# One transformer layer with latent attention, windowed attention and gated FFN

A Trainium2 kernel in raw Bass, and a series of changes to it. Each change is traced through the code, then its result is given.

Each engine runs its own block of instructions, and counting semaphores order them. Weights stream through the two-slot `ring`; ACT copies each unit into `wHi` as F32R, the vector engine subtracts it into `wLo`, and `mm3` forms three products (high by high, high by low, low by high) in PSUM, with `w_used` counting finished units. A norm group is squared by ACT into `sq`, summed over partitions by a PE matmul with ones, rooted by ACT, then inverted and scaled by the vector engine. Groups with a `split` pass each scaled tile through a two-slot `tmp`, from which ACT writes the high part and the vector engine the low part; the others are scaled in place. The 25-tile buffer `big` holds `uT` and `QT` and is overlaid at other times by tensors such as `cqHi`, `hidHi` and the cache pages.

## The inputs

The reference program's inputs, by name, type and shape:

~~~text
x_prompt: float32 [1, 512, 1024]
x_sample: float32 [8, 4, 1024]
cache_latent: float32 [1, 160, 128, 256]
cache_krope: float32 [1, 160, 128, 32]
cache_swa_k: float32 [1, 8, 2048, 8, 64]
cache_swa_v: float32 [1, 8, 2048, 8, 64]
page_table: int32 [8, 16]
p_prompt: float32 [1, 1, 512, 256]
p_sample: float32 [1, 8, 4, 256]
g_attn: float32 [1, 1024]
w_in: float32 [1, 1024, 2592]
g_qa: float32 [1, 768]
w_qb: float32 [1, 768, 768]
g_kva: float32 [1, 256]
w_kvb: float32 [1, 256, 1024]
g_qn: float32 [1, 64]
g_qr: float32 [1, 32]
g_kn: float32 [1, 64]
g_kr: float32 [1, 32]
g_qs: float32 [1, 64]
g_ks: float32 [1, 64]
g_oa: float32 [1, 512]
g_ob: float32 [1, 512]
w_o: float32 [1, 1024, 1024]
g_ffn: float32 [1, 1024]
w_gate: float32 [1, 1024, 2816]
w_up: float32 [1, 1024, 2816]
w_down: float32 [1, 2816, 1024]
g_ple: float32 [1, 1024]
w_ple_gate: float32 [1, 1024, 1024]
b_ple_gate: float32 [1, 1024]
w_ple_proj: float32 [1, 256, 1024]
~~~

## The kernel

This version passes the check below. Parts that the changes do not touch are left out, as marked.

~~~python
from contextlib import ExitStack
import concourse.bass as bass
from concourse import mybir
F32 = mybir.dt.float32
F32R = mybir.dt.float32r
I32 = mybir.dt.int32
ACT = mybir.ActivationFunctionType
ALU = mybir.AluOpType
AX = mybir.AxisListType
ADD_ALL = bass.bass_isa.ReduceOp.add
MAX_ALL = bass.bass_isa.ReduceOp.max
P = 128
D = 1024
KD = D // P
NP_ = 512
NB, NQ = 8, 4
NS = NB * NQ
T = NP_ + NS
HT = T // 2
H = 8
NOPE, ROPE, HQ = 64, 32, 96
QL, KVL = 768, 256
KQ, KC = QL // P, KVL // P
DFF = 2816
KF = DFF // P
HD = 64
HP = H // 2
PAST, PAGE = 2048, 128
NPG = PAST // PAGE
POOL = 160
PLE = 256
EPS = 1e-6
NEG = -1e30
SC_A = HQ ** -0.5
SC_B = HD ** -0.5
NIN = 21
NU = 17
U_CQ, U_LAT, U_KR, U_QS, U_KS = 0, 6, 8, 9, 13
HALVES = (12, 10)
SLOT = HALVES[0] * P
REC = 512
STR = (PAST - REC) // 16
NKW = 896 + NS
LOOP_LINKS = 9
NT_W = 9
PR = 8
C_ONE, C_B64, C_B96, C_RS, C_RQ, C_ID = (i * P for i in range(6))
C_MA = 6 * P
C_MB = C_MA + 512
C_CS = C_MB + 512
C_SS = C_CS + T
C_CQ = C_SS + T
C_SQ = C_CQ + T
C_MN = C_SQ + T
C_MW = C_MN + NB * 32
C_MX = C_MW + 896
NC_ = C_MX + NB * 32
G_ATT, G_FFN, G_PLE, B_PLE, G_QA, G_KVA, G_Q, G_K, G_QS, G_KS, G_OA, G_OB, G_EPS, NG = (
    0, 8, 16, 24, 32, 38, 40, 41, 42, 43, 44, 48, 52, 53)
W_IN, W_QB = 0, NIN
W_O = W_QB + H
W_GU = W_O + KD
W_DN = W_GU + 2 * HALVES[0]
W_GU2 = W_DN + KD
W_DN2 = W_GU2 + 2 * HALVES[1]
W_PL = W_DN2 + KD
def build(nc, x, cst, gains, win, wqb, wk, wv, wkt, wo, wgu, wdn, wdn2, wpl, plt, pgt, pgk, pgl, ck, cv, pt,
          y, o_lat, o_kr, o_ks, o_vs, o_ck, o_cv):
    with ExitStack() as ctx:
        place = [-(-nc.sbuf_base // 32) * 32]
        def at(name, shape, off, dt=F32):
            return nc.alloc_sbuf_tensor_at(name, shape, dt, offset=off)
        def room(cols):
            off = place[0]
            place[0] = off + -(-cols * 4 // 32) * 32
            assert place[0] <= nc.sbuf_usable_end, place[0]
            return off
        def sb(name, shape, dt=F32):
            n = 1
            for x in shape[1:]:
                n *= x
            return at(name, shape, room(n), dt)
        def sem(name):
            return ctx.enter_context(nc.semaphore(name))
        hT = sb("hT", [P, KD, T])
        o_a, o_b, o_big = room(KD * T), room(KD * T), room(25 * T)
        aT = at("aT", [P, KD, T], o_a)
        aHi = at("aHi", [P, KD, T], o_a, F32R)
        aLo = at("aLo", [P, KD, T], o_b, F32R)
        big = at("big", [P, 25 * T], o_big)
        uT = big[:, 0:NU * T].rearrange("p (t n) -> p t n", n=T)
        QT = big[:, NU * T:].rearrange("p (t n) -> p t n", n=T)
        cqHi = at("cqHi", [P, KQ, T], o_big, F32R)
        hidHi = at("hidHi", [P, HALVES[0], T], o_big, F32R)
        hidLo = at("hidLo", [P, HALVES[0], T], o_big + HALVES[0] * T * 4, F32R)
        plHi = at("plHi", [P, 2, T], o_big, F32R)
        plLo = at("plLo", [P, 2, T], o_big + 2 * T * 4, F32R)
        pgT = big[:, 0:PR * 256].rearrange("p (s n) -> p s n", s=PR)
        pgR = big[:, PR * 256:PR * 384].rearrange("p (s n) -> p s n", s=PR)
        cK = big[:, NU * T:NU * T + HP * 896].rearrange("p (c n) -> p c n", c=HP)
        kv1 = at("kv1", [P, H * T], o_b)
        KT = kv1[:, :].rearrange("p (t n) -> p t n", n=T)
        pgL = kv1[:, 0:NPG * KVL].rearrange("p (t n) -> p t n", n=KVL)
        kv2 = sb("kv2", [P, 8 * 512])
        vA = kv2[:, 0:2048].rearrange("p (t n) -> p t n", n=512)
        vB = kv2[:, 2048:4096].rearrange("p (t n) -> p t n", n=512)
        wkT = kv2[0:NOPE, 0:2048].rearrange("p (h n) -> p h n", h=H)
        cVr = kv2[:, 0:2048].rearrange("p (j n) -> p j n", j=4)
# ... lines 109 to 116 left out
        C = sb("C", [P, NC_])
        G = sb("G", [P, NG])
# ... lines 119 to 121 left out
        R = sb("R", [P, 2, T])
# ... lines 123 to 127 left out
        S = sq[:, :, :].rearrange("p a n -> p (a n)")[:, 0:544].rearrange("p (t c) -> p t c", c=32)
        E = sq[:, :, :].rearrange("p a n -> p (a n)")[:, 544:1088].rearrange("p (t c) -> p t c", c=32)
# ... lines 130 to 145 left out
        ssq = sb("ssq", [P, P])
        rkN = sb("rkN", [NS, H])
        sN = sb("sN", [NS, 32])
        mx = sb("mx", [P, 32])
        mxa = sb("mxa", [P, 32])
        es = sb("es", [P, 32])
        st = sb("st", [P, 16])
        ptab = sb("ptab", [1, NB * NPG], I32)
        ps = [ctx.enter_context(nc.psum_tensor(f"ps{i}", [P, 2, 512], F32)) for i in range(4)]
        s_c, s_c2, s_x, s_g, s_wk, s_wkt, s_plt, s_pt = (sem(n) for n in (
            "const_in", "tables_in", "x_in", "gains_in", "wkv_in", "wkt_in", "plt_in", "ptab_in"))
        w_in_ = [sem(f"w_in{i}") for i in range(2)]
        w_hi, w_lo = sem("w_hi"), sem("w_lo")
        n_tmp, n_hi, n_lo = sem("norm_tmp"), sem("norm_hi"), sem("norm_lo")
        h_tmp, h_hi, h_lo, pl_hi, pl_lo = (sem(n) for n in ("hid_tmp", "hid_hi", "hid_lo", "plt_hi", "plt_lo"))
        w_used = sem("unit_done")
        n_sq, n_squ, n_rt, n_out, n_rot, n_nc, n_rope = (sem(n) for n in (
            "norm_sq", "norm_summed", "norm_root", "norm_out", "rot_mm", "rope_cos", "rope_out"))
        vs_mm, vs_ev, in_ev, qb_ev, k_mm, k_ev, v_mm, v_ev = (sem(n) for n in (
            "vs_mm", "vs_ev", "in_ev", "qb_ev", "k_mm", "k_ev", "v_mm", "v_ev"))
        kr_b, tn_mm, tn_ev, kn_sq, kn_ss = (sem(n) for n in (
            "krope_spread", "latnew_mm", "latnew_ev", "knew_sq", "knew_ssq"))
        a_s, a_sm, a_e, a_p, a_t, a_tc, a_pv, a_o, a_nm = (sem(n) for n in (
            "att_scores", "att_max", "att_exp", "att_probs", "att_turned", "att_turned_sb", "att_pv", "att_out",
            "att_negmax"))
        dve = sem("dve_chain")
        p_set, p_qg, p_ab, p_all = (sem(n) for n in ("prep_zero", "prep_qg", "prep_absorb_mm", "prep_all"))
        q_st, k_raw, k_sq, k_ss, r_used, m_sc, m_cp, w_sc = (sem(n) for n in (
            "queries_staged", "kraw_mm", "kraw_sq", "kraw_ssq", "page_used", "mla_scores", "mla_scores_cp",
            "swa_scores"))
        k_rt, m_mx, m_ar, m_sub, m_e, m_es, m_pv, m_o = (sem(n) for n in (
# ... lines 177 to 181 left out
        pl_in, ck_in, cv_in = sem("pages_in"), sem("ck_in"), sem("cv_in")
        passed, passed_v, passed_t = sem("pool_passed"), sem("dve_passed"), sem("pe_passed")
        oa_mm, oa_ev = sem("oa_mm"), sem("oa_ev")
        wo_ev, gu_act, pl_act, pl_mul = (sem(n) for n in ("wo_ev", "silu", "ple_gate", "ple_gated"))
        gu_ev, dn_ev, pl_ev = ([sem(f"{n}{j}") for j in range(2)] for n in ("gateup_ev", "down_ev", "ple_ev"))
        out_c, out_s, out_y = sem("copies_out"), sem("states_out"), sem("y_out")
        def cm(off, rows=slice(0, P), n=P):
            return C[rows, off:off + n]
        FULL, LO, MID = slice(0, P), slice(0, HQ), slice(NOPE, HQ)
        groups = []
        def group(tiles, rows, ones, n, gain, w=T, rope=None, split=None):
            groups.append(dict(src=tiles, dst=tiles, rows=rows, ones=ones, n=n, gain=gain, w=w, rope=rope, split=split))
            return len(groups) - 1
        a_split = (aHi, aLo)
        g_x = group([hT[:, k, :] for k in range(KD)], FULL, cm(C_ONE), D, G_ATT, split=a_split)
        g_cq = group([uT[:, k, :] for k in range(KQ)], FULL, cm(C_ONE), QL, G_QA, split=(cqHi, aLo))
        g_lat = group([uT[:, U_LAT + k, :] for k in range(KC)], FULL, cm(C_ONE), KVL, G_KVA)
        g_kr = group([uT[MID, U_KR, :]], MID, C[MID, C_B96 + NOPE:C_B96 + HQ], ROPE, G_K, rope=(C_RQ, C_CQ, C_SQ))
        g_qs = [group([uT[:, U_QS + i, :]], FULL, cm(C_B64), HD, G_QS, rope=(C_RS, C_CS, C_SS)) for i in range(HP)]
        g_ks = [group([uT[:, U_KS + i, :]], FULL, cm(C_B64), HD, G_KS, rope=(C_RS, C_CS, C_SS)) for i in range(HP)]
        g_qh = [group([QT[LO, h, :]], LO, C[LO, C_B96:C_B96 + HQ], None, G_Q, rope=(C_RQ, C_CQ, C_SQ)) for h in range(H)]
        LOW = slice(0, NOPE)
        g_kh = [group([KT[LOW, h, 0:NP_]], LOW, C[LOW, C_B96:C_B96 + NOPE], NOPE, G_K, w=NP_) for h in range(H)]
        g_oa = group([aT[:, k, :] for k in range(HP)], FULL, cm(C_ONE), H * HD, G_OA, split=a_split)
        g_ob = group([aT[:, HP + k, :] for k in range(HP)], FULL, cm(C_ONE), H * HD, G_OB, split=(aHi[:, HP:KD, :], aLo[:, HP:KD, :]))
        g_f = group([hT[:, k, :] for k in range(KD)], FULL, cm(C_ONE), D, G_FFN, split=a_split)
        g_p = group([hT[:, k, :] for k in range(KD)], FULL, cm(C_ONE), D, G_PLE, split=a_split)
        tiles_before = [sum(len(g["src"]) for g in groups[:i]) for i in range(len(groups) + 1)]
        ropes_before = [sum(g["rope"] is not None for g in groups[:i]) for i in range(len(groups) + 1)]
        splits_before = [sum(len(g["src"]) for g in groups[:i] if g["split"]) for i in range(len(groups) + 1)]
        def norm_squares(g):
            q = groups[g]
            rows, w = q["rows"], q["w"]
            for j, src in enumerate(q["src"]):
                k = tiles_before[g] + j
                if k >= 2:
                    nc.scalar.wait_ge(n_squ, k - 1)
                nc.scalar.activation(sq[rows, k % 2, 0:w], src, ACT.Square).then_inc(n_sq, 1)
        def norm_root(g):
            q = groups[g]
            rows, w = q["rows"], q["w"]
            nc.scalar.wait_ge(n_squ, tiles_before[g + 1])
            if g >= 2:
                nc.scalar.wait_ge(n_out, g - 1)
            scale = 1.0 / q["n"] if rows == FULL else 1.0
            nc.scalar.activation(R[rows, g % 2, 0:w].rearrange("p (a n) -> p a n", a=2),
                                 ps[2 + g % 2][rows, :, 0:w // 2], ACT.Sqrt, scale=scale,
                                 bias=G[rows, G_EPS:G_EPS + 1]).then_inc(n_rt, 1)
        def act_hi(g):
            q = groups[g]
            for j in range(len(q["src"])):
                k = splits_before[g] + j
                nc.scalar.wait_ge(n_tmp, k + 1)
                nc.scalar.activation(q["split"][0][:, j, :], tmp[:, k % 2, :], ACT.Copy).then_inc(n_hi, 1)
        def act_norms(gs, between=None):
            norm_squares(gs[0])
            for i, g in enumerate(gs):
                if i + 1 < len(gs):
                    norm_squares(gs[i + 1])
                norm_root(g)
                if between and i == 0:
                    between()
                if groups[g]["split"]:
                    act_hi(g)
        def dve_lo(g, j):
            q = groups[g]
            k = splits_before[g] + j
            nc.vector.wait_ge(n_hi, k + 1)
            nc.vector.tensor_tensor(q["split"][1][:, j, :], tmp[:, k % 2, :], q["split"][0][:, j, :].bitcast(F32),
                                    ALU.subtract).then_inc(n_lo, 1)
        def act_weight(u, width, i=0):
            nc.scalar.wait_ge(w_in_[u % 2], i * 8 + 16 * (u // 2 + 1))
            if u >= 2:
                nc.scalar.wait_ge(w_used, i + (u - 1))
            nc.scalar.activation(wHi[:, u % 2, 0:width], ring[:, u % 2, 0:width], ACT.Copy).then_inc(w_hi, 1)
        def dve_weight(u, width, i=0):
            nc.vector.wait_ge(w_hi, i + (u + 1))
            nc.vector.tensor_tensor(wLo[:, u % 2, 0:width], ring[:, u % 2, 0:width], wHi[:, u % 2, 0:width].bitcast(F32),
                                    ALU.subtract).then_inc(w_lo, 1)
        def pe_norm(g):
            q = groups[g]
            rows, hw = q["rows"], q["w"] // 2
            if g >= 2:
                nc.tensor.wait_ge(n_rt, g - 1)
            for j in range(len(q["src"])):
                k = tiles_before[g] + j
                nc.tensor.wait_ge(n_sq, k + 1)
                for a in range(2):
                    last = nc.tensor.matmul(ps[2 + g % 2][rows, a, 0:hw], q["ones"], sq[rows, k % 2, a * hw:(a + 1) * hw],
                                            start=(j == 0), stop=(j == len(q["src"]) - 1))
                last.then_inc(n_squ, 1)
        def pe_rot(g):
            q = groups[g]
            rows, w, i = q["rows"], q["w"], ropes_before[g]
            nc.tensor.wait_ge(n_out, g + 1)
            if i >= 1:
                nc.tensor.wait_ge(n_rope, i)
            for a in range(2):
                last = nc.tensor.matmul(ps[1][rows, a, 0:HT], C[rows, q["rope"][0] + rows.start:q["rope"][0] + rows.stop],
                                        q["dst"][0][:, a * HT:(a + 1) * HT], start=True, stop=True)
            last.then_inc(n_rot, 1)
        def pe_norms(gs):
            for i, g in enumerate(gs):
                pe_norm(g)
                if i and groups[gs[i - 1]]["rope"]:
                    pe_rot(gs[i - 1])
            if groups[gs[-1]]["rope"]:
                pe_rot(gs[-1])
        def pool_cos(g):
            q = groups[g]
            rows, i = q["rows"], ropes_before[g]
            nc.gpsimd.wait_ge(n_out, g + 1)
            if i >= 1:
                nc.gpsimd.wait_ge(n_rope, i)
            nc.gpsimd.tensor_tensor(tmp[rows, 0, :], q["dst"][0], C[rows, q["rope"][1]:q["rope"][1] + T],
                                    ALU.mult).then_inc(n_nc, 1)
        chain = dict(base=0, n=0)
        def link(ins):
            chain["n"] += 1
            ins.then_inc(dve, 1)
            nc.vector.wait_ge(dve, chain["base"] + chain["n"])
        def dve_scale(g, between=None):
            q = groups[g]
            rows, w = q["rows"], q["w"]
            nc.vector.wait_ge(n_rt, g + 1)
            link(nc.vector.reciprocal(R[rows, g % 2, 0:w], R[rows, g % 2, 0:w]))
            for j, (src, dst) in enumerate(zip(q["src"], q["dst"])):
                gc = q["gain"] + (j if len(q["src"]) > 1 else 0)
                if q["split"]:
                    k = splits_before[g] + j
                    if k >= 2:
                        nc.vector.wait_ge(n_lo, k - 1)
                    nc.vector.scalar_tensor_tensor(out=tmp[:, k % 2, :], in0=src, scalar=G[rows, gc:gc + 1], in1=R[rows, g % 2, 0:w],
                                                   op0=ALU.mult, op1=ALU.mult).then_inc(n_tmp, 1)
                    if j == 1 and between:
                        between()
                    if j >= 1:
                        dve_lo(g, j - 1)
                    continue
                last = nc.vector.scalar_tensor_tensor(out=dst, in0=src, scalar=G[rows, gc:gc + 1], in1=R[rows, g % 2, 0:w],
                                                      op0=ALU.mult, op1=ALU.mult)
            if q["split"]:
                dve_lo(g, len(q["src"]) - 1)
                nc.vector.wait_ge(n_lo, splits_before[g + 1])
                nc.vector.sem_inc(n_out, 1)
            else:
                last.then_inc(n_out, 1)
        def dve_rope(g):
            q = groups[g]
            rows, i = q["rows"], ropes_before[g]
            nc.vector.wait_ge(n_rot, i + 1)
            link(nc.vector.tensor_tensor(tmp[rows, 1, :].rearrange("p (a n) -> p a n", a=2), ps[1][rows, :, 0:HT],
                                         C[rows, q["rope"][2]:q["rope"][2] + T].rearrange("p (a n) -> p a n", a=2),
                                         ALU.mult))
            nc.vector.wait_ge(n_nc, i + 1)
            nc.vector.tensor_tensor(q["dst"][0], tmp[rows, 0, :], tmp[rows, 1, :], ALU.add).then_inc(n_rope, 1)
        def dve_norms(gs):
            for i, g in enumerate(gs):
                dve_scale(g)
                if i and groups[gs[i - 1]]["rope"]:
                    dve_rope(gs[i - 1])
            if groups[gs[-1]]["rope"]:
                dve_rope(gs[-1])
        RUN1 = [g_cq, g_lat, g_kr]
        RUN2 = g_qs + g_ks
        RUN3 = g_qh + g_kh
        def mm3(u, cols, pair, rows, x, i=0, k0=0, nk=KD, kw=P, step=0, first=True, last=True):
            if i is not None:
                nc.tensor.wait_ge(w_lo, i + (u + 1))
            hi, lo = wHi[:, u % 2, :], wLo[:, u % 2, :]
            for k in range(nk):
                if step:
                    nc.tensor.wait_ge(n_lo, step + k)
                c = slice((k0 + k) * kw, (k0 + k) * kw + cols)
                for z, (w, xx) in enumerate(((hi, x[0]), (hi, x[1]), (lo, x[0]))):
                    for a in range(2):
                        ins = nc.tensor.matmul(pair[rows, a, 0:HT], w[:, c], xx[:, k, a * HT:(a + 1) * HT],
                                               start=(first and k == 0 and z == 0), stop=(last and k == nk - 1 and z == 2))
            return ins
        def sp_weight(u, src, i=0):
            if u >= 2:
                nc.sync.wait_ge(w_lo, i + (u - 1))
            nc.sync.dma_start(ring[:, u % 2, 0:src.shape[-1]], src).then_inc(w_in_[u % 2], 16)
        def sp_weight_loop(u0, n, src):
            pairs = src.rearrange("(f j) p n -> j f p n", j=2)
            with nc.sync.Fori(0, n // 2) as f:
                for j in range(2):
                    sp_weight(u0 + j, pairs[j, bass.ds(f, 1), :, :].rearrange("a p n -> p (a n)"), f * 2)
        units = [(h, i) for h in range(2 * H) for i in range(4)]
        def heads(h):
            if h < H:
                return QT[LO, h, :], KT[LO, h, :], vA
            r = slice((h % 2) * HD, (h % 2) * HD + HD)
            c = (h - H) // 2
            return uT[r, U_QS + c, :], uT[r, U_KS + c, :], vB
        W_WIDE, QB_WIDE, PL_WIDE = KD * P, KQ * HQ, (KD + 2) * P
        DN_WIDE = tuple(n * P for n in HALVES)
# ... lines 379 to 401 left out
                def load_page_T(t):
                    src = bass.ds(page[t], 1)
                    sp.dma_start(pgT[:, t % PR, :], pgt[src, :, :].rearrange("a p n -> p (a n)")).then_inc(pg_in[t % PR], 16)
                    sp.dma_start(pgR[MID, t % PR, :], pgk[src, :, :].rearrange("a p n -> p (a n)")).then_inc(pg_in[t % PR], 16)
# ... lines 406 to 437 left out
        def _(pool):
            HALF = (PAST - NQ) // 2
            def copy_k(b, z):
                c = slice(2 * z, 2 * z + 2)
                pool.dma_start(o_ck[b, c].rearrange("c p n -> (c p n)").rearrange("(a n) -> a n", a=32),
                               ck[b, c].rearrange("c p n -> (c p n)").rearrange("(a n) -> a n", a=32)).then_inc(out_c, 16)
            def copy_v(b, z):
                pool.dma_start(o_cv[b, z * HALF:(z + 1) * HALF, :],
                               cv[b, NQ + z * HALF:NQ + (z + 1) * HALF, :]).then_inc(out_c, 16)
            for k in range(8):
                pool.wait_ge(w_used, 2 * k + 1)
                copy_k(k // 2, k % 2)
            pool.wait_ge(s_c2, 16)
# ... lines 451 to 455 left out
            pool.wait_ge(n_rope, 1 + len(RUN2))
            pool.dma_start(o_lat, uT[:, U_LAT:U_LAT + KC, :]).then_inc(out_s, 16)
            pool.dma_start(o_kr, uT[MID, U_KR, :]).then_inc(out_s, 16)
            pool.dma_start(o_ks, uT[:, U_KS:U_KS + HP, :]).then_inc(out_s, 16)
            pool.wait_ge(vs_ev, 5)
            pool.dma_start(o_vs.rearrange("(t p) n -> p t n", p=P), vB).then_inc(out_s, 16)
# ... lines 462 to 482 left out
            for b in range(4, NB):
                for k in range(4):
                    pool.wait_ge(w_used, W_GU + 14 * (b - 4) + 3 * k + 1)
                    (copy_v if k % 2 else copy_k)(b, k // 2)
            pool.wait_ge(out_c, 16 * 4 * NB)
        @block.scalar
        def _(act):
            act.wait_ge(s_x, 16)
            act.wait_ge(s_g, 16)
            act.wait_ge(s_c, 16)
            act_norms([g_x], lambda: (act_weight(0, W_WIDE), act_weight(1, W_WIDE)))
            def in_copy(m):
                act.wait_ge(w_used, W_IN + m + 1)
                rows = MID if m == U_KR else FULL
                dst = uT[rows, m, :] if m < NU else QT[:, m - NU, :]
                act.activation(dst.rearrange("p (a n) -> p a n", a=2), ps[m % 2][rows, :, 0:HT], ACT.Copy).then_inc(in_ev, 1)
                act_weight(m + 2, W_WIDE if m + 2 < NIN else QB_WIDE)
            for m in range(U_QS):
                in_copy(m)
            act.wait_ge(in_ev, U_QS)
            act_norms(RUN1)
            for m in range(U_QS, NIN):
                in_copy(m)
            for t in range(5):
                act.wait_ge(vs_mm, t + 1)
                act.activation(vB[:, t, :] if t < 4 else vNew[:, :], ps[1][0:P if t < 4 else NS, t % 2, :], ACT.Copy).then_inc(vs_ev, 1)
            for h in range(H):
                norm_squares(RUN2[h])
                act.wait_ge(w_used, W_QB + h + 1)
                act.activation(QT[LO, h, :].rearrange("p (a n) -> p a n", a=2), ps[0][LO, :, 0:HT], ACT.Copy).then_inc(qb_ev, 1)
                norm_root(RUN2[h])
                act_weight(W_QB + h + 2, QB_WIDE if h + 2 < H else W_WIDE) if h + 2 < H else None
            for h in range(H):
                act.wait_ge(k_mm, h + 1)
                act.activation(KT[LOW, h, 0:NP_], ps[0][LOW, h % 2, :], ACT.Copy).then_inc(k_ev, 1)
            for t in range(4):
                act.wait_ge(v_mm, t + 1)
                act.activation(vA[:, t, :], ps[0][:, t % 2, :], ACT.Copy).then_inc(v_ev, 1)
            act.wait_ge(v_mm, 5)
            act.wait_ge(n_rope, ropes_before[RUN2[-1] + 1])
            act.activation(tmp[0:NS, 0, 0:512], ps[0][0:NS, 0, :], ACT.Square).then_inc(kn_sq, 1)
            act.wait_ge(tn_mm, 1)
            act.activation(latNew[:, :], ps[0][0:NS, 1, 0:KVL], ACT.Copy).then_inc(tn_ev, 1)
            act.wait_ge(k_ev, H)
            act.wait_ge(qb_ev, H)
# ... lines 528 to 530 left out
            for n in range(len(units) + 4):
# ... lines 532 to 537 left out
                if n >= 4:
# ... lines 539 to 541 left out
                    if m >= 2:
                        act.wait_ge(a_pv, m - 1)
                    act.activation(prT[:, m % 2, 0:w], ps[1][:, m % 2, 0:w], ACT.Copy).then_inc(a_tc, 1)
            with act.Fori(0, NB) as b:
                act.wait_ge(w_nm, b + 1)
# ... lines 547 to 555 left out
                act.activation(Rf[:, 0:256], ps[2][:, 0, 0:256], ACT.Copy)
                act.activation(Rf[0:NS, 256:288], ps[2][0:NS, 0, 256:288], ACT.Copy).then_inc(w_tc, 1)
                act.wait_ge(k_ss, b * NPG + NPG)
                act.activation(ssq[:, :], ssq[:, :], ACT.Sqrt, scale=1.0 / NOPE, bias=G[:, G_EPS:G_EPS + 1]).then_inc(k_rt, 1)
                act.wait_ge(m_sub, b + 1)
                act.activation(E, S, ACT.Exp, scale=SC_A).then_inc(m_e, 1)
            act.wait_ge(oa_mm, 1)
            act.activation(aT[:, 0:HP, NP_:T], ps[0][:, 0, 0:HP * NS].rearrange("p (c n) -> p c n", c=HP), ACT.Copy).then_inc(oa_ev, 1)
            act.wait_ge(oa_ev, 1)
            act.wait_ge(w_o, NB)
# ... lines 566 to 572 left out
            def act_ffn(w0, wd, tiles, width, before, after):
                def gate_up(f, j, nxt):
                    act_weight(w0 + 2 * j + 2, nxt[0], f * 4)
                    act.wait_ge(w_used, f * 4 + (w0 + 2 * j + 2))
                    act.wait_ge(h_tmp, f * 2 + (before + j))
                    act.activation(tmp[:, j, :].rearrange("p (a n) -> p a n", a=2), ps[2 * j][:, :, 0:HT],
                                   ACT.Silu).then_inc(gu_act, 1)
                    act_weight(w0 + 2 * j + 3, nxt[1], f * 4)
                    act.wait_ge(h_tmp, f * 2 + (before + j + 1))
                    dst = hidHi[:, bass.ds(f * 2 + j, 1), :].rearrange("p a n -> p (a n)")
                    act.activation(dst, sq[:, j, :], ACT.Copy).then_inc(h_hi, 1)
                with act.Fori(0, tiles // 2 - 1) as f:
                    for j in range(2):
# ... lines 586 to 598 left out
            act.wait_ge(s_plt, 16)
            act.activation(plHi[:, :, :], plT, ACT.Copy).then_inc(pl_hi, 1)
            act_norms([g_p])
            def act_ple(m, j, more):
                act.wait_ge(w_used, m + (W_PL + j + 1))
                act.wait_ge(pl_mul, m + j)
                act.activation(tmp[:, j, :].rearrange("p (a n) -> p a n", a=2), ps[2 * j][:, :, 0:HT],
                               ACT.Sigmoid, bias=G[:, bass.ds(m + (B_PLE + j), 1)]).then_inc(pl_act, 1)
                if more:
                    act_weight(W_PL + j + 2, PL_WIDE, m)
# ... lines 609 to 614 left out
        def _(pe):
# ... lines 616 to 618 left out
            def in_tile(m):
                if m >= 2:
                    pe.wait_ge(in_ev, m - 1)
                cols, rows = (HQ, LO) if m == U_KR else (P, FULL)
                mm3(W_IN + m, cols, ps[m % 2], rows, a_split, step=1 if m == 0 else 0).then_inc(w_used, 1)
            for m in range(U_QS + 2):
                in_tile(m)
            for g in RUN1:
                pe_norm(g)
            for m in range(U_QS + 2, NIN):
                in_tile(m)
            pe.wait_ge(in_ev, NIN)
            for t in range(5):
                n = P if t < 4 else NS
                if t >= 2:
                    pe.wait_ge(vs_ev, t - 1)
                for c in range(HP):
                    last = pe.transpose(ps[1][0:n, t % 2, c * P:(c + 1) * P], QT[:, c, t * P:t * P + n], cm(C_ID))
                last.then_inc(vs_mm, 1)
            pe.wait_ge(vs_ev, 5)
            pe.wait_ge(s_c2, 16)
            pe_rot(g_kr)
            for h in range(H):
                if h:
                    pe.wait_ge(qb_ev, h)
                mm3(W_QB + h, HQ, ps[0], LO, (cqHi, aLo), nk=KQ, kw=HQ).then_inc(w_used, 1)
                pe_norm(RUN2[h])
                if h:
                    pe_rot(RUN2[h - 1])
            pe_rot(RUN2[-1])
            pe.wait_ge(s_wk, 32)
            pe.wait_ge(qb_ev, H)
            for h in range(H):
                if h >= 2:
                    pe.wait_ge(k_ev, h - 1)
                for k in range(KC):
                    last = mm(ps[0][LOW, h % 2, :], wK[:, k, h * NOPE:(h + 1) * NOPE], uT[:, U_LAT + k, 0:NP_],
                              start=(k == 0), stop=(k == KC - 1))
                last.then_inc(k_mm, 1)
            for t in range(5):
                pe.wait_ge(k_ev, H) if t < 2 else pe.wait_ge(v_ev, t - 1)
# ... lines 660 to 670 left out
            pe.wait_ge(n_rope, ropes_before[-1])
            pe.wait_ge(n_out, g_kh[-1] + 1)
            pe.wait_ge(tn_ev, 1)
            pe.wait_ge(kn_sq, 1)
            for n in range(len(units) + 5):
                if n < len(units):
# ... lines 677 to 680 left out
                    mm(ps[0][:, n % 2, 0:(i + 1) * P], q[:, i * P:(i + 1) * P], k[:, 0:(i + 1) * P],
                       start=True, stop=True).then_inc(a_s, 1)
                if n >= 3 and n - 3 < len(units):
                    m = n - 3
# ... lines 685 to 712 left out
            with pe.Fori(0, NB) as b:
# ... lines 714 to 769 left out
                for t in range(NPG + 1):
                    lhs, rhs = (E[:, t, :], pgL[:, t, :]) if t < NPG else (E[0:NS, t, :], latNew[:, :])
                    mm(ps[3][0:NS, 0, 0:KVL], lhs, rhs, start=(t == 0), stop=(t == NPG))
                mm(ps[3][0:NS, 0, KVL:KVL + 1], es[:, :], C[:, C_ONE:C_ONE + 1], start=True, stop=True).then_inc(m_pv, 1)
                pe.wait_ge(m_cp, b * 5 + 4)
                pe.wait_ge(w_on, b + 1)
# ... lines 776 to 792 left out
            for m in range(KD):
                if m >= 2:
                    pe.wait_ge(wo_ev, m - 1)
                mm3(W_O + m, P, ps[m % 2], FULL, a_split, step=0 if m else splits_before[g_oa] + 1).then_inc(w_used, 1)
            pe_norms([g_f])
            def pe_ffn(w0, wd, tiles, before):
                def gate_up(f, j, step=0):
                    pe.wait_ge(gu_ev[j], f + before // 2)
                    for z in range(2):
                        mm3(w0 + 2 * j + z, P, ps[2 * j + z], FULL, a_split, i=f * 4, step=0 if z else step).then_inc(w_used, 1)
                if not before:
                    gate_up(0, 0, splits_before[g_f] + 1)
# ... lines 805 to 809 left out
                with pe.Fori(0, KD // 2) as m:
                    for j in range(2):
                        pe.wait_ge(dn_ev[j], m + (KD // 2 if before else 0))
                        if j == 0:
                            pe.wait_ge(gu_ev[1], (before + tiles) // 2)
                        mm3(wd + j, P, ps[j], FULL, (hidHi, hidLo), i=m * 2, nk=tiles).then_inc(w_used, 1)
            pe_ffn(W_GU, W_DN, HALVES[0], 0)
            pe.wait_ge(dn_ev[0], KD // 2)
# ... lines 818 to 820 left out
            pe.wait_ge(pl_lo, 1)
            def ple(m, j, step=0):
                pe.wait_ge(pl_ev[j], m)
                mm3(W_PL + j, P, ps[2 * j], FULL, a_split, i=m * 2, step=step)
                mm3(W_PL + j, P, ps[2 * j + 1], FULL, (plHi, plLo), i=None, k0=KD, nk=2).then_inc(w_used, 1)
            ple(0, 0, splits_before[g_p] + 1)
            ple(0, 1)
            with pe.Fori(1, KD // 2) as m:
                for j in range(2):
                    ple(m, j)
        @block.vector
        def _(v):
            v.wait_ge(s_x, 16)
            v.wait_ge(s_g, 16)
            v.wait_ge(s_c, 16)
            dve_scale(g_x, lambda: (dve_weight(0, W_WIDE), dve_weight(1, W_WIDE)))
            def in_weight(m):
                dve_weight(m + 2, W_WIDE if m + 2 < NIN else QB_WIDE)
            for m in range(U_QS):
                in_weight(m)
            for g in RUN1:
                dve_scale(g)
            for m in range(U_QS, NIN):
                in_weight(m)
            v.wait_ge(s_c2, 16)
            dve_rope(g_kr)
            for h in range(H):
                dve_scale(RUN2[h])
                if h + 2 < H:
                    dve_weight(W_QB + h + 2, QB_WIDE)
                if h:
                    dve_rope(RUN2[h - 1])
            dve_rope(RUN2[-1])
            v.wait_ge(n_rope, 1)
            v.wait_ge(w_used, W_QB + H)
            v.tensor_copy(KT[MID, :, 0:NP_], uT[MID, U_KR:U_KR + 1, 0:NP_].broadcast_to([ROPE, H, NP_])).then_inc(kr_b, 1)
            v.wait_ge(kn_sq, 1)
            v.tensor_reduce(rkN[:, :], tmp[0:NS, 0, 0:512].rearrange("p (h d) -> p h d", h=H), AX.X, ALU.add).then_inc(kn_ss, 1)
            v.wait_ge(qb_ev, H)
            v.wait_ge(k_ev, H)
# ... lines 861 to 863 left out
            for n in range(len(units) + 5):
                if n < len(units):
# ... lines 866 to 875 left out
                    v.wait_ge(a_sm, n + 1)
                    v.tensor_scalar(st[:, k:k + 1], st[:, 8 + k:9 + k], -1.0, None, ALU.mult).then_inc(a_nm, 1)
                if n >= 2 and n - 2 < len(units):
                    m = n - 2
# ... lines 880 to 882 left out
                    link(v.reciprocal(st[:, 12 + k:13 + k], st[:, 4 + k:5 + k]))
                    v.tensor_scalar(pr[:, k, 0:w], pr[:, k, 0:w], st[:, 12 + k:13 + k], None, ALU.mult).then_inc(a_p, 1)
                if n >= 5:
                    h, i = units[n - 5]
# ... lines 887 to 890 left out
            v.wait_ge(n_rope, ropes_before[-1])
            v.tensor_scalar(qg[:, :, :], QT[LOW, :, NP_:T], G[LOW, G_K:G_K + 1], None, ALU.mult).then_inc(p_qg, 1)
            link(v.memset(S, NEG))
            link(v.memset(qw[:, :], 0.0))
# ... lines 895 to 905 left out
            with v.Fori(0, NB) as b:
# ... lines 907 to 916 left out
                link(v.tensor_reduce(sm[:, 7:8], sm[:, 0:3], AX.X, ALU.max))
                v.tensor_scalar(sm[:, 5:6], sm[:, 7:8], -1.0, None, ALU.mult).then_inc(w_nm, 1)
                for t in range(NPG):
                    v.wait_ge(k_sq, b * NPG + (t + 1))
# ... lines 921 to 942 left out
                v.wait_ge(m_ar, b + 1)
                v.tensor_tensor(S, S, mxa[:, :].unsqueeze(1).broadcast_to([P, NPG + 1, 32]), ALU.subtract).then_inc(m_sub, 1)
                v.wait_ge(m_e, b + 1)
                v.tensor_reduce(es[:, :], E.rearrange("p t c -> p c t"), AX.X, ALU.add).then_inc(m_es, 1)
# ... lines 947 to 975 left out
                def gate_up(f, j, nxt):
                    dve_weight(w0 + 2 * j + 2, nxt, f * 4)
                    v.wait_ge(gu_act, f * 2 + (before + j + 1))
                    v.tensor_tensor(sq[:, j, :].rearrange("p (a n) -> p a n", a=2), ps[2 * j + 1][:, :, 0:HT],
                                    tmp[:, j, :].rearrange("p (a n) -> p a n", a=2), ALU.mult).then_inc(h_tmp, 1)
                    dve_weight(w0 + 2 * j + 3, nxt, f * 4)
                    v.wait_ge(h_hi, f * 2 + (before + j + 1))
                    one = bass.ds(f * 2 + j, 1)
                    v.tensor_tensor(hidLo[:, one, :].rearrange("p a n -> p (a n)"), sq[:, j, :],
                                    hidHi[:, one, :].rearrange("p a n -> p (a n)").bitcast(F32), ALU.subtract).then_inc(h_lo, 1)
                    v.sem_inc(gu_ev[j], 1)
# ... lines 987 to 992 left out
                def down(m, j, u, wide, i):
                    dve_weight(u, wide, i)
                    v.wait_ge(w_used, m + (wd + j + 1))
                    h2 = hT[:, bass.ds(m + j, 1), :].rearrange("p t (a n) -> p (t a) n", a=2)
                    v.tensor_tensor(h2, ps[j][:, :, 0:HT], h2, ALU.add).then_inc(dn_ev[j], 1)
# ... lines 998 to 1009 left out
            def ple(m, j, more):
                v.wait_ge(pl_act, m + (j + 1))
                t2 = tmp[:, j, :].rearrange("p (a n) -> p a n", a=2)
                o2 = sq[:, j, :].rearrange("p (a n) -> p a n", a=2)
                v.tensor_tensor(o2, ps[2 * j + 1][:, :, 0:HT], t2, ALU.mult).then_inc(pl_mul, 1)
                if more:
                    dve_weight(W_PL + j + 2, PL_WIDE, m)
                v.wait_ge(pl_mul, m + (j + 1))
                h2 = hT[:, bass.ds(m + j, 1), :].rearrange("p t (a n) -> p (t a) n", a=2)
                v.tensor_tensor(h2, o2, h2, ALU.add).then_inc(pl_ev[j], 1)
# ... lines 1020 to 1024 left out
def constants():
# ... lines 1026 to 1034 left out
    pos = np.concatenate([np.arange(NP_), np.tile(PAST + np.arange(NQ), NB)]).astype(np.float32)
    def rope(rot, cs, sn, starts, half, theta):
        inv = np.float32(theta) ** (-np.arange(half, dtype=np.float32) / np.float32(half))
        ang = pos[None] * inv[:, None]
        c[:, cs:cs + T] = 1
        for s0 in starts:
            for j in range(half):
                a, b = s0 + j, s0 + half + j
                c[b, rot + a] = -1
                c[a, rot + b] = 1
                c[a, cs:cs + T] = c[b, cs:cs + T] = np.cos(ang[j])
                c[a, sn:sn + T] = c[b, sn:sn + T] = np.sin(ang[j])
    rope(C_RS, C_CS, C_SS, (0, 64), 8, 500000.0)
    rope(C_RQ, C_CQ, C_SQ, (64,), 16, 10000.0)
    def multiplicity(dist):
        n = sum((dist >= 0) & (dist <= w) & (dist % d == 0) for w, d in ((128, 1), (512, 4), (2048, 16)))
        return np.where(n > 0, np.log(np.maximum(n, 1)) / SC_B, NEG)
# ... lines 1052 to 1058 left out
    c[:NS, C_MW:C_MW + 896] = np.tile(multiplicity(PAST + q[:, None] - key[None]), (H, 1))
    for b in range(NB):
# ... lines 1061 to 1065 left out
        c[:NS, C_MN + b * 32:C_MN + (b + 1) * 32] = np.tile(np.where(same & (dist >= 0), 0, NEG), (1, H))
        c[:NS, C_MX + b * 32:C_MX + (b + 1) * 32] = np.tile(np.where(same_t, multiplicity(dist_t), NEG), (H, 1))
    return c
def kernel(**inputs):
# ... lines 1070 to 1073 left out
    def tiles(w, width, start=0):
        k = w.shape[0] // P
        return w[:, start:start + width].reshape(k, P, width).transpose(1, 0, 2).reshape(P, k * width)
    def feat(x):
        return x.T.reshape(-1, P, x.shape[0]).transpose(1, 0, 2)
# ... lines 1079 to 1125 left out
    args = [nc.dram_tensor(f"in_{k}", v.shape, mybir.dt.from_np(v.dtype), kind="ExternalInput").ap() for k, v in arr.items()]
    args += [nc.dram_tensor(f"out_{k}", s, F32, kind="ExternalOutput").ap() for k, s in outs.items()]
# ... lines 1128 to 1130 left out
    def rows(x, width):
        x = x.reshape(width, T).T
        return x[:NP_], x[NP_:]
# ... lines 1134 to 1145 left out
~~~

## The check

Each version is built for the chip and then run in the instruction-level simulator with its race detector on. The run must end, and the outputs must be finite and agree with the reference within bounds. A version can fail by a data race (a PSUM bank conflict among them), a semaphore race, a deadlock, NaN or inf, wrong values, a read of memory that it has not written, or a refusal by the build. The simulator fills memory that was never written with NaN and refuses most reads of bytes that still belong to an earlier tile.

## Change 1, to the kernel above

~~~diff
--- before.py
+++ after.py
@@ -194,7 +194,7 @@
             return len(groups) - 1
         a_split = (aHi, aLo)
         g_x = group([hT[:, k, :] for k in range(KD)], FULL, cm(C_ONE), D, G_ATT, split=a_split)
-        g_cq = group([uT[:, k, :] for k in range(KQ)], FULL, cm(C_ONE), QL, G_QA, split=(cqHi, aLo))
+        g_cq = group([uT[:, k, :] for k in range(KQ)], FULL, cm(C_ONE), QL, G_QA)
         g_lat = group([uT[:, U_LAT + k, :] for k in range(KC)], FULL, cm(C_ONE), KVL, G_KVA)
         g_kr = group([uT[MID, U_KR, :]], MID, C[MID, C_B96 + NOPE:C_B96 + HQ], ROPE, G_K, rope=(C_RQ, C_CQ, C_SQ))
         g_qs = [group([uT[:, U_QS + i, :]], FULL, cm(C_B64), HD, G_QS, rope=(C_RS, C_CS, C_SS)) for i in range(HP)]
~~~

The change drops the split argument from g_cq, so that group's norm now writes its result in place in uT, while the W_QB calls of mm3 still read cqHi and aLo. Two things are to be checked: whether aLo holds the low part of the normalized g_cq tiles when those calls read it, and whether the bytes of uT under cqHi serve as their F32R high part.

`dve_lo` writes the low parts, and `dve_scale` calls it only under `if q["split"]:`. Before the `W_QB` calls the only group still taking that branch is `g_x`, whose `KD` = 8 tiles leave the residuals of the normalized layer input in `aLo`. The six `g_cq` tiles now take the `out=dst` branch, so `aLo` never receives their low part, and every `(hi, x[1])` product of the `W_QB` calls would be wrong.

`cqHi` is a tensor of its own at `o_big`: 6 * 544 * 4 = 13056 bytes per partition, the bytes of `uT` tiles 0 to 5, which are views of `big`. Its one writer was `act_hi` through `q["split"][0]`. Now `in_copy` and `dve_scale` write those bytes through `big`, and nothing writes `cqHi`.

`mm3` takes `(hi, x[0])` at `z` = 0, so the first `W_QB` matmul reads `cqHi` before any `W_QB` matmul reads `aLo`. The bytes still belong to `big`, and the simulator refuses the read. That refusal is the simulator's rule; on a chip the stale `aLo` would still spoil the sums.

Verdict: it reads memory that it has not written, or goes out of bounds.

Result: the version read memory that it had not written, or went out of bounds.

~~~text
RuntimeError: Attempt to read data for sbuf tensor cqHi_54 (id: 11) accessed memory that's potentially conflicting with
  - big_53 (line 72, 
~~~

## Change 2, to the kernel above

~~~diff
--- before.py
+++ after.py
@@ -90,7 +90,6 @@
         big = at("big", [P, 25 * T], o_big)
         uT = big[:, 0:NU * T].rearrange("p (t n) -> p t n", n=T)
         QT = big[:, NU * T:].rearrange("p (t n) -> p t n", n=T)
-        cqHi = at("cqHi", [P, KQ, T], o_big, F32R)
         hidHi = at("hidHi", [P, HALVES[0], T], o_big, F32R)
         hidLo = at("hidLo", [P, HALVES[0], T], o_big + HALVES[0] * T * 4, F32R)
         plHi = at("plHi", [P, 2, T], o_big, F32R)
@@ -158,6 +157,7 @@
         w_hi, w_lo = sem("w_hi"), sem("w_lo")
         n_tmp, n_hi, n_lo = sem("norm_tmp"), sem("norm_hi"), sem("norm_lo")
         h_tmp, h_hi, h_lo, pl_hi, pl_lo = (sem(n) for n in ("hid_tmp", "hid_hi", "hid_lo", "plt_hi", "plt_lo"))
+        cq_hi, cq_lo = sem("cq_hi"), sem("cq_lo")
         w_used = sem("unit_done")
         n_sq, n_squ, n_rt, n_out, n_rot, n_nc, n_rope = (sem(n) for n in (
             "norm_sq", "norm_summed", "norm_root", "norm_out", "rot_mm", "rope_cos", "rope_out"))
@@ -194,7 +194,7 @@
             return len(groups) - 1
         a_split = (aHi, aLo)
         g_x = group([hT[:, k, :] for k in range(KD)], FULL, cm(C_ONE), D, G_ATT, split=a_split)
-        g_cq = group([uT[:, k, :] for k in range(KQ)], FULL, cm(C_ONE), QL, G_QA, split=(cqHi, aLo))
+        g_cq = group([uT[:, k, :] for k in range(KQ)], FULL, cm(C_ONE), QL, G_QA)
         g_lat = group([uT[:, U_LAT + k, :] for k in range(KC)], FULL, cm(C_ONE), KVL, G_KVA)
         g_kr = group([uT[MID, U_KR, :]], MID, C[MID, C_B96 + NOPE:C_B96 + HQ], ROPE, G_K, rope=(C_RQ, C_CQ, C_SQ))
         g_qs = [group([uT[:, U_QS + i, :]], FULL, cm(C_B64), HD, G_QS, rope=(C_RS, C_CS, C_SS)) for i in range(HP)]
@@ -345,18 +345,18 @@
         RUN1 = [g_cq, g_lat, g_kr]
         RUN2 = g_qs + g_ks
         RUN3 = g_qh + g_kh
-        def mm3(u, cols, pair, rows, x, i=0, k0=0, nk=KD, kw=P, step=0, first=True, last=True):
+        def mm3(u, cols, pair, rows, x, i=0, k0=0, nk=KD, kw=P, step=0, parts=None):
             if i is not None:
                 nc.tensor.wait_ge(w_lo, i + (u + 1))
             hi, lo = wHi[:, u % 2, :], wLo[:, u % 2, :]
             for k in range(nk):
                 if step:
-                    nc.tensor.wait_ge(n_lo, step + k)
+                    nc.tensor.wait_ge(parts or n_lo, step + k)
                 c = slice((k0 + k) * kw, (k0 + k) * kw + cols)
                 for z, (w, xx) in enumerate(((hi, x[0]), (hi, x[1]), (lo, x[0]))):
                     for a in range(2):
                         ins = nc.tensor.matmul(pair[rows, a, 0:HT], w[:, c], xx[:, k, a * HT:(a + 1) * HT],
-                                               start=(first and k == 0 and z == 0), stop=(last and k == nk - 1 and z == 2))
+                                               start=(k == 0 and z == 0), stop=(k == nk - 1 and z == 2))
             return ins
         def sp_weight(u, src, i=0):
             if u >= 2:
@@ -503,6 +503,9 @@
             act_norms(RUN1)
             for m in range(U_QS, NIN):
                 in_copy(m)
+            for k in range(KQ):
+                act.wait_ge(n_out, g_cq + 1)
+                act.activation(aHi[:, k, :], uT[:, k, :], ACT.Copy).then_inc(cq_hi, 1)
             for t in range(5):
                 act.wait_ge(vs_mm, t + 1)
                 act.activation(vB[:, t, :] if t < 4 else vNew[:, :], ps[1][0:P if t < 4 else NS, t % 2, :], ACT.Copy).then_inc(vs_ev, 1)
@@ -641,7 +644,7 @@
             for h in range(H):
                 if h:
                     pe.wait_ge(qb_ev, h)
-                mm3(W_QB + h, HQ, ps[0], LO, (cqHi, aLo), nk=KQ, kw=HQ).then_inc(w_used, 1)
+                mm3(W_QB + h, HQ, ps[0], LO, a_split, nk=KQ, kw=HQ, step=0 if h else 1, parts=cq_lo).then_inc(w_used, 1)
                 pe_norm(RUN2[h])
                 if h:
                     pe_rot(RUN2[h - 1])
@@ -842,6 +845,10 @@
                 dve_scale(g)
             for m in range(U_QS, NIN):
                 in_weight(m)
+            v.wait_ge(w_used, NIN)
+            for k in range(KQ):
+                v.wait_ge(cq_hi, k + 1)
+                v.tensor_tensor(aLo[:, k, :], uT[:, k, :], aHi[:, k, :].bitcast(F32), ALU.subtract).then_inc(cq_lo, 1)
             v.wait_ge(s_c2, 16)
             dve_rope(g_kr)
             for h in range(H):
~~~

The change normalizes g_cq in place in uT, then splits it into aHi and aLo under new semaphores cq_hi and cq_lo, and removes cqHi and mm3's first and last arguments. Two things are to be checked: whether every W_IN matmul has finished reading aHi and aLo before they are overwritten, and whether every W_QB matmul reads them only after the new split has written them.

Each of the 21 `W_IN` units increments `w_used` on its last matmul, and the Trainium skill's TensorE page says matmuls start and complete in program order. ACT meets `act.wait_ge(w_used, W_IN + m + 1)` with `m` = 20, a wait for 21, before the first of its six new copies into `aHi`; the vector engine has `v.wait_ge(w_used, NIN)`, also 21. `g_x`'s subtractions, which read `aHi`, precede `n_out` = 1, and the copies wait for `n_out` >= 2. Both buffers are free when overwritten.

That second `n_out` increment sits on the sixth in-place `g_cq` write. Copy `k` raises `cq_hi`; subtraction `k` waits for `cq_hi` >= k + 1 and raises `cq_lo`. Head 0 passes `step` = 1, so PE waits for `cq_lo` >= 1 + k before reading tile `k`, covering both parts. Heads 1 to 7 follow the wait for 6 in PE's program.

No circle forms: the copies wait for `w_used` = 21 and `n_out` = 2, both produced ahead of the new lines. `splits_before` recounts itself, so `g_oa` starts at 8.

Verdict: it passes the check.

Result: the version passed the check.

## Change 3, on top of change 2

~~~diff
--- before.py
+++ after.py
@@ -351,7 +351,7 @@
             hi, lo = wHi[:, u % 2, :], wLo[:, u % 2, :]
             for k in range(nk):
                 if step:
-                    nc.tensor.wait_ge(parts or n_lo, step + k)
+                    nc.tensor.wait_ge(n_lo, step + k)
                 c = slice((k0 + k) * kw, (k0 + k) * kw + cols)
                 for z, (w, xx) in enumerate(((hi, x[0]), (hi, x[1]), (lo, x[0]))):
                     for a in range(2):
~~~

The change makes mm3 wait on n_lo at every stepped call, so the parts argument that passes cq_lo is no longer used. Two things are to be checked: whether the first W_QB matmuls read aHi only after ACT has copied the query tiles into it, and whether they read aLo only after the vector engine's subtractions have written it.

ACT's six copies into `aHi` stand in its block before the five activations that raise `vs_ev`. The Trainium skill's PSUM page calls ScalarE's queue strict FIFO, and PE passes `pe.wait_ge(vs_ev, 5)` before the first `W_QB` call. The `aHi` reads are therefore ordered without any help from `mm3`.

`n_lo` is raised once per `dve_lo`, and in the version it starts from the only split group before `W_QB` is `g_x`, with 8 tiles. The first `W_IN` unit already waited for `n_lo` up to 8. Head 0 passes `step` = 1, so its waits ask for `n_lo` >= 1 to 6, all met long before. The six new subtractions raise `cq_lo`, which no printed line now waits on.

PE's latest other ties to the vector engine before that call are `n_out` >= 4 in `pe_rot(g_kr)` and `w_lo` >= 22 in `mm3`. Both are satisfied by instructions standing ahead of `v.wait_ge(w_used, NIN)`, hence ahead of the subtractions. At `k` = 0, `z` = 1 the matmul reads `aLo[:, 0]` with nothing ordering it after its write: a race on `aLo`.

Verdict: it fails with a data race.

Result: the version failed with a data race.

~~~text
RaceCondition: Single-core race (core 0)
READ(aLo_52) without proper synchronization with prior op WRITE(aLo_52) which is DVE instruction #53, but this READ is only synchronized with DVE instructions through #51.
Prior Instruction I-6581 : DVE TensorTensor wait:S[cq_hi]>=1 out=[dt.float32r@aLo_52_set:[[4352, 128], [1, 544]]] in=[dt.float32@big_53_set:[[13600, 128], [1, 544]], dt.float32@aHi_51_set:[[4352, 128], [1, 544]]] op=AluOpType.subtract  update:S[cq_lo]++1
Current Instruction I-3331 :  PE Matmult out=[dt.float32@ps0_set:[[1024, 96], [1, 272]]] in=[dt.float32r@aLo_52_set:[[4352, 128], [1, 272]], dt.float32r@wHi_63_set+1536:[[3072, 128], [1, 96]]] start_tensor_calc=False stop_tensor_calc=False tile_size=(128, 128) tile_position=(0, 0) 
~~~
